# A change to a kernel

A Trainium2 kernel in Tile. Each change is traced through the code before it is run; then its result is given, and at the end why.

## The inputs

From the reference program:

~~~python
D_MODEL = 1024
BATCH = 1
SEQ = 512
DEPTH = 1
CHUNK = 64
CONV_WIDTH = 31
CONV_DIM = D_MODEL
RWKV_DIM = D_MODEL
RWKV_HEAD = 64
RWKV_HEADS = RWKV_DIM // RWKV_HEAD
DECAY_LORA = 64
AAA_LORA = 64
GATE_LORA = 128
D_FF = 4 * D_MODEL
N_BRANCH = 2
RMS_EPS = 1e-6
LN_EPS = 1e-5
GN_EPS = 64e-5
RWKV_COLS = 3 * RWKV_DIM + DECAY_LORA + AAA_LORA + GATE_LORA
IN_COLS = 2 * CONV_DIM + RWKV_COLS + N_BRANCH * D_MODEL
kernel_name = 'hybrid_conformer_rwkv7_adaln_block'
_first_inputs = setup_inputs
_narrow_inputs = setup_inputs
~~~

The reference program's inputs, by name, type and shape:

~~~text
x: float32 [1, 512, 1024]
c: float32 [1, 1024]
w_ada: float32 [1, 1024, 6144]
b_ada: float32 [1, 6144]
g_norm1: float32 [1, 1024]
w_in: float32 [1, 1024, 7424]
conv_w: float32 [1, 31, 1024]
conv_b: float32 [1, 1024]
conv_ln_g: float32 [1, 1024]
conv_ln_b: float32 [1, 1024]
w_conv_pw: float32 [1, 1024, 1024]
b_conv_pw: float32 [1, 1024]
rwkv_mix: float32 [1, 3328]
rwkv_w0: float32 [1, 1024]
rwkv_w2: float32 [1, 64, 1024]
rwkv_a0: float32 [1, 1024]
rwkv_a2: float32 [1, 64, 1024]
rwkv_g2: float32 [1, 128, 1024]
rwkv_k_k: float32 [1, 1024]
rwkv_k_a: float32 [1, 1024]
rwkv_r_k: float32 [1, 16, 64]
rwkv_gn_g: float32 [1, 1024]
rwkv_gn_b: float32 [1, 1024]
w_rwkv_o: float32 [1, 1024, 1024]
w_out: float32 [1, 1024, 1024]
g_norm2: float32 [1, 1024]
w_ff1: float32 [1, 1024, 4096]
w_ff2: float32 [1, 4096, 1024]
g_final: float32 [1024]
~~~

## The kernel

This version passes the check below.

~~~python
from contextlib import ExitStack
import concourse.bass as bass
import concourse.tile as tile
from concourse import mybir
from concourse._compat import with_exitstack
F32 = mybir.dt.float32
F32R = mybir.dt.float32r
AF = mybir.ActivationFunctionType
ALU = mybir.AluOpType
AX = mybir.AxisListType
PSUM = bass.MemoryType.PSUM
P = 128
T = 512
D = 1024
KC = 8
C = 64
NCH = 8
TAPS = 31
PAD = TAPS - 1
KAPPA = 0.6065306597126334
VEC = {}
_n = 0
for _name, _w in (
    ("c", 8), ("b_ada", 48), ("g_norm1", 8), ("conv_b", 8), ("ln_g", 8), ("ln_b", 8), ("b_pw", 8),
    ("mix", 26), ("w0", 8), ("a0", 8), ("k_k", 8), ("k_a", 8), ("r_k", 8), ("gn_g", 8), ("gn_b", 8),
    ("g_norm2", 8), ("g_final", 8), ("conv_w", 8 * TAPS),
):
    VEC[_name] = (_n, _w)
    _n += _w
NVEC = _n
CST = {}
_n = 0
for _name, _w in (("ident", 128), ("gmask", 128), ("blk", 128), ("ones", 128), ("blk32", 32), ("e32", 128),
                  ("cmask", 512), ("sel4", 1)):
    CST[_name] = (_n, _w)
    _n += _w
NCST = _n
@with_exitstack
def tile_block(ctx: ExitStack, tc: tile.TileContext, xT, vec, cst, x0, w_ada, w_in, w2a2, g2w,
               w_pw, w_o, w_out, w_ff1, w_ff2, out, dbg=None):
    nc = tc.nc
    sb = ctx.enter_context(tc.tile_pool(name="sb", bufs=1))
    pools = {}
    ps = ctx.enter_context(tc.tile_pool(name="ps", bufs=1, space=PSUM))
    dve, act, pool, pe = nc.vector, nc.scalar, nc.gpsimd, nc.tensor
    cnt = [0]
    def nm(s):
        cnt[0] += 1
        return f"{s}{cnt[0]}"
    def t2k(shape=(P, T), dt=F32, tag="t2k", bufs=9):
        return sb.tile(list(shape), dt, name=nm(tag), tag=tag, bufs=bufs)
    def b8(dt=F32, shape=(P, 4, T)):
        return sb.tile(list(shape), dt, name=nm("b8"), tag="b8", bufs=8)
    def g8(dt=F32, shape=(P, 4, T)):
        return pools["B"].tile(list(shape), dt, name=nm("g8"), tag="g8", bufs=8)
    def psum(tag, bufs, shape=(P, T)):
        return ps.tile(list(shape), F32, name=nm(tag), tag=tag, bufs=bufs)
    def pmisc(shape=(P, T)):
        return psum("misc", 2, shape)
    vt = sb.tile([P, NVEC], F32, name="vt")
    nc.sync.dma_start(vt, vec)
    ct = sb.tile([P, NCST], F32, name="ct")
    nc.scalar.dma_start(ct, cst)
    def V(name, j=0, w=1):
        o = VEC[name][0] + j
        return vt[:, o:o + w]
    def K(name):
        o, w = CST[name]
        return ct[:, o:o + w]
    ident, gmask, blk, ones, blk32, e32, sel4 = (K(n) for n in ("ident", "gmask", "blk", "ones", "blk32", "e32", "sel4"))
    cols = sb.tile([P, 136], F32, name="cols")
    ada = cols[:, 0:48]
    mix1 = cols[:, 48:74]
    ka1 = cols[:, 74:82]
    G1 = cols[:, 82:90]
    G2 = cols[:, 90:98]
    eps = cols[:, 98:101]
    csil = cols[:, 104:112]
    for i, e in enumerate((1e-6, 1e-5, 64e-5)):
        pool.memset(eps[:, i:i + 1], e)
    act.activation(csil, V("c", 0, 8), AF.Silu)
    cs32 = sb.tile([P, KC, 32], F32, name="cs32")
    dve.tensor_copy(cs32, csil.unsqueeze(2).to_broadcast([P, KC, 32]))
    dve.tensor_scalar(mix1, V("mix", 0, 26), -1.0, 1.0, ALU.mult, ALU.add)
    dve.tensor_scalar(ka1, V("k_a", 0, 8), -1.0, 1.0, ALU.mult, ALU.add)
    def ada_part(m, half, src):
        pa = pmisc()
        for j in range(4):
            for kc in range(KC):
                q = kc % 4
                pe.matmul(pa[32 * q:32 * q + 32, j * P:(j + 1) * P], cs32[:, kc, :], src(kc, j),
                          start=kc < 4, stop=kc >= 4, tile_position=(0, 32 * q))
        row = t2k()
        act.copy(row, pa)
        pc = pmisc((P, 4))
        for j in range(4):
            pe.matmul(pc[:, j:j + 1], row[:, j * P:(j + 1) * P], sel4, start=True, stop=True)
        o = m * 8 + half * 4
        dve.tensor_tensor(ada[:, o:o + 4], pc, V("b_ada", o, 4), ALU.add)
    xt = []
    for i in range(2):
        xb = b8()
        nc.sync.dma_start(xb, xT[i * 512:(i + 1) * 512].rearrange("(k p) t -> p k t", p=P))
        xt.append(xb)
    for m in (1, 0):
        for half in range(2):
            ch = []
            for i in range(2):
                wa = b8(shape=(P, KC, 256))
                c0 = m * D + half * 512 + i * 256
                eng = nc.sync if i == 0 else nc.scalar
                eng.dma_start(wa, w_ada[:, c0:c0 + 256].rearrange("(k p) c -> p k c", p=P))
                ch.append(wa)
            ada_part(m, half, lambda kc, j: ch[j // 2][:, kc, (j % 2) * P:(j % 2) * P + P])
    dve.scalar_tensor_tensor(G1, ada[:, 8:16], 1.0, V("g_norm1", 0, 8), ALU.add, ALU.mult)
    def rms(src):
        pss = psum("ch", 2)
        for kc in range(KC):
            sq = t2k()
            act.activation(sq, src(kc), AF.Square)
            pe.matmul(pss, ones, sq, start=kc == 0, stop=kc == KC - 1)
        rt = t2k()
        act.activation(rt, pss, AF.Sqrt, scale=1.0 / D, bias=eps[:, 0:1])
        rs = t2k()
        dve.reciprocal(rs, rt)
        return rs
    def pair(al=None):
        t = [(al or b8)(F32R) for _ in range(2)]
        return lambda kc: t[kc // 4][:, kc % 4, :]
    def modulate(src, G, shift):
        rs = rms(src)
        H, L = pair(), pair()
        for kc in range(KC):
            t = t2k()
            dve.scalar_tensor_tensor(t, src(kc), G[:, kc:kc + 1], rs, ALU.mult, ALU.mult)
            act.activation(H(kc), t, AF.Identity, bias=shift[:, kc:kc + 1])
            dve.scalar_tensor_tensor(L(kc), t, shift[:, kc:kc + 1], H(kc), ALU.add, ALU.subtract)
        return H, L
    hH, hL = modulate(lambda kc: xt[kc // 4][:, kc % 4, :], G1, ada[:, 0:8])
    def dense(src, r0, c0, aH, aL, eng=None):
        raw = sb.tile([P, KC, P], F32, name=nm("raw"), tag="raw", bufs=3)
        nc.sync.dma_start(raw, src[r0:r0 + D, c0:c0 + P].rearrange("(k p) c -> p k c", p=P))
        wH = sb.tile([P, KC, P], F32R, name=nm("wH"), tag="wH", bufs=2)
        wL = sb.tile([P, KC, P], F32R, name=nm("wL"), tag="wL", bufs=2)
        act.copy(wH, raw)
        (eng or pool).tensor_tensor(wL, raw, wH, ALU.subtract)
        acc = psum("mm", 2)
        for kc in range(KC):
            pe.matmul(acc, wH[:, kc, :], aH(kc), start=kc == 0, stop=False)
            pe.matmul(acc, wH[:, kc, :], aL(kc), start=False, stop=False)
            pe.matmul(acc, wL[:, kc, :], aH(kc), start=False, stop=kc == KC - 1)
        return acc
    def w_in_block(c0):
        return dense(w_in, 0, c0, hH, hL)
    def shifted(acc, dst, j):
        act.activation(dst, acc, AF.Copy, scale=mix1[:, j:j + 1])
        dve.scalar_tensor_tensor(dst[:, 1:T], acc[:, 0:T - 1], V("mix", j), dst[:, 1:T], ALU.mult, ALU.add)
    R0 = 2 * D
    xwa = sb.tile([P, T], F32, name="xwa")
    sgx = sb.tile([P, T], F32, name="sgx")
    shifted(w_in_block(R0 + 3 * D), xwa, 24)
    act.activation(xwa[0:64, :], xwa[0:64, :], AF.Tanh)
    shifted(w_in_block(R0 + 3 * D + P), sgx, 25)
    act.activation(sgx, sgx, AF.Sigmoid)
    conv_out = [b8(), b8()]
    def conv_in(p):
        acc_b = w_in_block(D + p * P)
        sz = t2k()
        act.activation(sz, acc_b, AF.Sigmoid)
        z = sb.tile([P, PAD + T], F32, name=nm("z"), tag="z", bufs=3)
        pool.memset(z[:, 0:PAD], 0.0)
        acc_a = w_in_block(p * P)
        dve.tensor_tensor(z[:, PAD:], acc_a, sz, ALU.mult)
        return z
    def conv_taps(p, z):
        acc = psum("conv", 1)
        w = lambda j: V("conv_w", p * TAPS + j)
        act.activation(acc, z[:, 0:T], AF.Identity, scale=w(0), bias=V("conv_b", p))
        for j in range(1, TAPS):
            o = acc if j < TAPS - 1 else conv_out[p // 4][:, p % 4, :]
            dve.scalar_tensor_tensor(o, z[:, j:j + T], w(j), acc, ALU.mult, ALU.add)
    yo = [b8(), b8()]
    NB = 2
    def r3(ap):
        return ap.rearrange("p (c t) -> p c t", t=C)
    def atile(tag, shape, bufs=1):
        return pools["A"].tile(list(shape), F32, name=nm(tag), tag=tag, bufs=bufs)
    class Grp:
        pass
    def group_prep(g):
        G = Grp()
        G.AR = atile("AR", (P, NB, NCH, 2 * C))
        G.UV = atile("UV", (P, NB, NCH, 2, C))
        G.bkT = atile("bkT", (P, NB, NCH, 2, C))
        G.G = atile("G", (P, NB, 2, NCH, P))
        G.PC = atile("PC", (P, NB, NCH), 2)
        ks = []
        pss = pmisc()
        for b in range(NB):
            p = g * NB + b
            k = t2k()
            shifted(w_in_block(R0 + D + p * P), k, 8 + p)
            ks.append(k)
            sq = t2k()
            act.activation(sq, k, AF.Square, scale=V("k_k", p))
            pe.matmul(pss[32 * b:32 * b + 32, :], blk32, sq, start=True, stop=True, tile_position=(0, 32 * b))
        rn = t2k()
        act.activation(rn[0:64, :], pss[0:64, :], AF.Sqrt)
        dve.tensor_scalar(rn[0:64, :], rn[0:64, :], 1e-12, None, ALU.max)
        dve.reciprocal(rn[0:64, :], rn[0:64, :])
        for b in range(NB):
            p = g * NB + b
            k = ks[b]
            w2t = sb.tile([P, P], F32, name=nm("w2t"), tag="w2t", bufs=2)
            nc.sync.dma_start(w2t, w2a2[:, p * P:(p + 1) * P])
            pw = pmisc()
            pe.matmul(pw, w2t[0:64, :], xwa[0:64, :], start=True, stop=True)
            sg = t2k()
            act.activation(sg, pw, AF.Sigmoid, bias=V("w0", p))
            pa = pmisc()
            pe.matmul(pa, w2t[64:128, :], xwa[64:128, :], start=True, stop=True)
            a = t2k()
            act.activation(a, pa, AF.Sigmoid, bias=V("a0", p))
            cum = t2k()
            dve.tensor_tensor_scan(cum, K("cmask"), sg, 0.0, ALU.mult, ALU.add)
            Pt = atile("Pt", (P, NCH, C + 1), 2)
            pool.memset(Pt[:, :, 0:1], 1.0)
            act.activation(Pt[:, :, 1:], r3(cum), AF.Exp, scale=-KAPPA)
            pool.tensor_copy(G.PC[:, b, :], Pt[:, :, C])
            Pi = t2k()
            act.activation(Pi, cum, AF.Exp, scale=KAPPA)
            prn = pmisc()
            pe.matmul(prn, e32[32 * b:32 * b + 32, :], rn[32 * b:32 * b + 32, :], start=True, stop=True)
            kkn = t2k()
            dve.scalar_tensor_tensor(kkn, k, V("k_k", p), prn, ALU.mult, ALU.mult)
            dve.scalar_tensor_tensor(G.AR[:, b, :, 0:C], r3(kkn), -1.0, Pt[:, :, 0:C], ALU.mult, ALU.mult)
            BK = atile("BK", (P, NCH, 3 * C), 2)
            pool.tensor_tensor(kkn, kkn, a, ALU.mult)
            dve.tensor_tensor(BK[:, :, C:2 * C], r3(kkn), r3(Pi), ALU.mult)
            act.activation(a, a, AF.Identity, scale=V("k_a", p), bias=ka1[:, p:p + 1])
            kp = t2k()
            pool.tensor_tensor(kp, k, a, ALU.mult)
            dve.tensor_tensor(BK[:, :, 0:C], r3(kp), r3(Pi), ALU.mult)
            act.copy(BK[64:128, :, 2 * C:3 * C], BK[64:128, :, 0:C])
            for cq in range(2):
                pt = pmisc((P, 4, 2, C))
                for i in range(4):
                    pe.transpose(pt[:, i].rearrange("p e t -> p (e t)"), BK[:, cq * 4 + i, 0:2 * C], ident)
                cs = slice(cq * 4, cq * 4 + 4)
                act.copy(G.bkT[:, b, cs, 0, :], pt[:, :, 0, :])
                act.copy(G.bkT[0:64, b, cs, 1, :], pt[64:128, :, 1, :])
                act.copy(G.bkT[64:128, b, cs, 1, :], pt[0:64, :, 1, :])
            r = t2k()
            shifted(w_in_block(R0 + p * P), r, p)
            dve.tensor_tensor(G.AR[:, b, :, C:2 * C], r3(r), Pt[:, :, 1:], ALU.mult)
            for e in range(2):
                for cq in range(2):
                    pg = pmisc((P, 4, P))
                    for i in range(4):
                        c = cq * 4 + i
                        pe.matmul(pg[:, i, :], BK[64 * e:64 * e + 64, c, C * e:C * e + 2 * C],
                                  G.AR[64 * e:64 * e + 64, b, c, :], start=True, stop=True)
                    dve.tensor_tensor(G.G[:, b, e, cq * 4:cq * 4 + 4, :], pg,
                                      gmask.unsqueeze(1).to_broadcast([P, 4, P]), ALU.mult)
            dve.scalar_tensor_tensor(r, r, V("r_k", p), kp, ALU.mult, ALU.mult)
            pb = pmisc()
            pe.matmul(pb, blk, r, start=True, stop=True)
            v = t2k()
            shifted(w_in_block(R0 + 2 * D + p * P), v, 16 + p)
            dve.tensor_tensor(yo[p // 4][:, p % 4, :], pb, v, ALU.mult)
            pv = pmisc((P, 4, 2, C))
            for i in range(4):
                pe.transpose(pv[:, i].rearrange("p e t -> p (e t)"), v[:, i * P:(i + 1) * P], ident)
            for par in range(2):
                for e in range(2):
                    act.copy(G.UV[64 * e:64 * e + 64, b, par::2, e, :], pv[64 * par:64 * par + 64, :, e, :])
        return G
    def group_solve(G):
        U = NB * NCH
        AD = atile("s4", (P, 2, NB, NCH, 32), 2)
        for q in range(4):
            d, e = q % 2, 1 - q // 2
            for h in range(2):
                act.copy(AD[32 * q:32 * q + 32, h], G.G[32 * q:32 * q + 32, :, e, :, 32 * d:32 * d + 32])
        AT = atile("s4", (P, 32, 32), 2)
        dve.transpose(AT, AD.rearrange("p h b c t -> p t (h b c)"))
        X = atile("X", (P, 32, 16))
        nc.sync.dma_start(X, x0.rearrange("p (t c) -> p t c", c=16))
        tmp = atile("tm", (P, 144))
        for s in range(31):
            n, w = 31 - s, s // 2 + 1
            tv = tmp[:, 0:n * w].rearrange("p (t c) -> p t c", c=w)
            dve.tensor_tensor(tv, AT[:, s + 1:32, s].unsqueeze(2).to_broadcast([P, n, w]),
                              X[:, s, 0:w].unsqueeze(1).to_broadcast([P, n, w]), ALU.mult)
            dve.tensor_tensor(X[:, s + 1:32, 0:w], X[:, s + 1:32, 0:w], tv, ALU.add)
        Xf = atile("s4", (P, 32, 16, 2), 2)
        act.copy(Xf[:, :, :, 0], X)
        dve.stream_shuffle(Xf[:, :, :, 1], X, [(i + 16) % 32 for i in range(32)])
        Xv = Xf.rearrange("p t c h -> p t (c h)")
        T1 = atile("s4", (P, 32, 32), 2)
        dve.transpose(T1.rearrange("p u c -> p c u"), Xv.rearrange("p t c -> p c t"))
        TT = atile("TT", (P, 32, 32))
        G.solved = dve.transpose(TT.rearrange("p u t -> p t u"), Xv)
        for q in range(4):
            d, e = q % 2, 1 - q // 2
            act.copy(G.G[32 * q:32 * q + 32, :, e, :, 32 * d:32 * d + 32],
                     TT[32 * q:32 * q + 32, 0:U, :].rearrange("p (b c) t -> p b c t", b=NB))
        W = atile("s4", (P, U, 32), 2)
        pw = pmisc((P, U, 32))
        px = pmisc((P, NB, NCH, 32))
        for lo in (0, 64):
            e = 1 - lo // 64
            for u in range(U):
                pe.matmul(pw[lo + 32:lo + 64, u, :], G.G[lo:lo + 32, u // NCH, e, u % NCH, 32:64], T1[lo:lo + 32, u, :],
                          start=True, stop=True, tile_position=(lo, lo + 32))
            act.copy(W[lo + 32:lo + 64], pw[lo + 32:lo + 64])
            for u in range(U):
                pe.matmul(px[lo:lo + 32, u // NCH, u % NCH, :], W[lo + 32:lo + 64, u, :], TT[lo + 32:lo + 64, u, :],
                          start=True, stop=True, tile_position=(lo + 32, lo))
            act.copy(G.G[lo:lo + 32, :, e, :, 32:64], px[lo:lo + 32])
    def group_chain(G):
        Y = atile("Yt", (P, NCH, NB, C))
        S = None
        heads = [(b, e) for b in range(NB) for e in range(2)]
        for c in range(NCH):
            pf = psum("ch", 2, (P, NB, C))
            for b, e in heads:
                lo, ot = 64 * e, 64 * (1 - e)
                if S is not None:
                    pe.matmul(pf[ot:ot + 64, b, :], G.AR[lo:lo + 64, b, c, 0:C], S[lo:lo + 64, b, :],
                              start=True, stop=False)
                pe.matmul(pf[ot:ot + 64, b, :], G.G[lo:lo + 64, b, e, c, 0:C], G.UV[lo:lo + 64, b, c, e, :],
                          start=S is None, stop=True)
            Fs = atile("F", (P, NB, C), 2)
            act.copy(Fs, pf)
            pu = psum("ch", 2, (P, NB, C))
            for b, e in heads:
                ot = 64 * (1 - e)
                pe.matmul(pu[ot:ot + 64, b, :], G.G[ot:ot + 64, b, e, c, 0:C], Fs[ot:ot + 64, b, :],
                          start=True, stop=True)
            act.copy(G.UV[64:128, :, c, 0, :], pu[64:128])
            dve.tensor_copy(G.UV[0:64, :, c, 1, :], pu[0:64])
            if c < NCH - 1:
                pn = psum("ch", 2, (P, NB, C))
                for b, e in heads:
                    lo = 64 * e
                    pe.matmul(pn[lo:lo + 64, b, :], G.bkT[:, b, c, e, :], G.UV[:, b, c, e, :], start=True, stop=True)
                Sn = atile("S", (P, NB, C), 2)
                pcb = G.PC[:, :, c].unsqueeze(2).to_broadcast([P, NB, C])
                if S is None:
                    dve.tensor_tensor(Sn, pn, pcb, ALU.mult)
                else:
                    sp = atile("sp", (P, NB, C))
                    dve.tensor_tensor(sp, pn, S, ALU.add)
                    dve.tensor_tensor(Sn, sp, pcb, ALU.mult)
            if c % 2 == 0:
                py = psum("Y", 1, (P, 2, NB, C))
            for b, e in heads:
                lo = 64 * e
                o = py[lo:lo + 64, c % 2, b, :]
                if S is not None:
                    pe.matmul(o, G.AR[lo:lo + 64, b, c, C:2 * C], S[lo:lo + 64, b, :], start=True, stop=False)
                pe.matmul(o, G.G[:, b, e, c, C:2 * C], G.UV[:, b, c, e, :], start=S is None, stop=True)
            if c % 2 == 1:
                act.copy(Y[:, c - 1:c + 1], py)
            if c < NCH - 1:
                S = Sn
        return Y
    def group_post(g, Y):
        N = NCH * NB
        Yv = Y.rearrange("p c b i -> p (c b) i")
        st = atile("st", (P, 4, N))
        dve.reduce_sum(st[:, 0, :], Yv, AX.X)
        dve.tensor_scalar(st[:, 0, :], st[:, 0, :], 1.0 / C, None, ALU.mult)
        dve.tensor_tensor(Yv, Yv, st[:, 0, :].unsqueeze(2).to_broadcast([P, N, C]), ALU.subtract)
        sq = atile("s4", (P, N, C), 2)
        act.activation(sq, Yv, AF.Square)
        dve.reduce_sum(st[:, 1, :], sq, AX.X)
        act.activation(st[:, 2, :], st[:, 1, :], AF.Sqrt, scale=1.0 / C, bias=eps[:, 2:3])
        dve.reciprocal(st[:, 3, :], st[:, 2, :])
        dve.tensor_tensor(Yv, Yv, st[:, 3, :].unsqueeze(2).to_broadcast([P, N, C]), ALU.mult)
        for b in range(NB):
            p = g * NB + b
            o = yo[p // 4][:, p % 4, :]
            pt = pmisc()
            for c in range(NCH):
                for lo in (0, 64):
                    pe.matmul(pt[lo:lo + 64, c * C:(c + 1) * C], Y[lo:lo + 64, c, b, :], ident[lo:lo + 64, lo:lo + 64],
                              start=True, stop=True)
            dve.scalar_tensor_tensor(o, pt, V("gn_g", p), o, ALU.mult, ALU.add)
            g2t = sb.tile([P, P], F32, name=nm("g2t"), tag="g2t", bufs=2)
            nc.sync.dma_start(g2t, g2w[:, p * P:(p + 1) * P])
            pg = pmisc()
            pe.matmul(pg, g2t, sgx, start=True, stop=True)
            dve.scalar_tensor_tensor(o, o, V("gn_b", p), pg, ALU.add, ALU.mult)
    def ada_late(m, half):
        ch = []
        for j in range(4):
            wa = sb.tile([P, KC, P], F32, name=nm("raw"), tag="raw", bufs=3)
            c0 = m * D + half * 512 + j * P
            nc.sync.dma_start(wa, w_ada[:, c0:c0 + P].rearrange("(k p) c -> p k c", p=P))
            ch.append(wa)
        ada_part(m, half, lambda kc, j: ch[j][:, kc, :])
    stA = ExitStack()
    pools["A"] = stA.enter_context(tc.tile_pool(name="rwkv", bufs=1))
    late = [(m, h) for m in (4, 3, 2, 5) for h in range(2)]
    GT0 = R0 + 3 * D + 2 * P
    dram = ctx.enter_context(tc.tile_pool(name="dram", bufs=1, space=bass.MemoryType.DRAM))
    gate_d = [dram.tile([P, T], F32, name=f"gate{j}", tag=f"gate{j}") for j in range(16)]
    def gate_in(j):
        t = t2k()
        act.activation(t, w_in_block(GT0 + j * P), AF.Sigmoid)
        nc.sync.dma_start(gate_d[j], t)
    def gate_out(j):
        t = t2k()
        nc.sync.dma_start(t, gate_d[j])
        return t
    INS = lambda i: getattr(i, "inst", getattr(i, "ins", i))
    conv_sched = [[1, 2], [3, 4], [5, 6], [7]]
    gate_sched = [range(0, 3), range(3, 6), range(6, 10), range(10, 16)]
    zs = {0: conv_in(0)}
    prev = None
    for g in range(4):
        G = group_prep(g)
        if prev is not None:
            group_post(g - 1, prev)
        group_solve(G)
        prev = group_chain(G)
        for p in ([0] if g == 0 else []) + conv_sched[g]:
            if p:
                zs[p] = conv_in(p)
            with tc.issue_after(INS(G.solved)):
                conv_taps(p, zs[p])
        for j in gate_sched[g]:
            gate_in(j)
        for i in range(2):
            ada_late(*late[g * 2 + i])
    group_post(3, prev)
    stA.close()
    pools["B"] = ctx.enter_context(tc.tile_pool(name="late", bufs=1))
    co = lambda j: conv_out[j // 4][:, j % 4, :]
    pm = psum("ch", 2)
    for j in range(KC):
        pe.matmul(pm, ones, co(j), start=j == 0, stop=j == KC - 1)
    mean = t2k()
    act.activation(mean, pm, AF.Copy, scale=1.0 / D)
    pvv = psum("ch", 2)
    for j in range(KC):
        dve.tensor_tensor(co(j), co(j), mean, ALU.subtract)
        sq = t2k()
        act.activation(sq, co(j), AF.Square)
        pe.matmul(pvv, ones, sq, start=j == 0, stop=j == KC - 1)
    rt = t2k()
    act.activation(rt, pvv, AF.Sqrt, scale=1.0 / D, bias=eps[:, 1:2])
    lrs = t2k()
    dve.reciprocal(lrs, rt)
    cH, cL = pair(), pair()
    for j in range(KC):
        dve.tensor_tensor(co(j), co(j), lrs, ALU.mult)
        act.activation(co(j), co(j), AF.Silu, scale=V("ln_g", j), bias=V("ln_b", j))
        act.copy(cH(j), co(j))
        pool.tensor_tensor(cL(j), co(j), cH(j), ALU.subtract)
    yH, yL = pair(g8), pair(g8)
    for j in range(KC):
        o = yo[j // 4][:, j % 4, :]
        act.copy(yH(j), o)
        dve.tensor_tensor(yL(j), o, yH(j), ALU.subtract)
    grt = [g8(), g8()]
    gr = lambda j: grt[j // 4][:, j % 4, :]
    for j in range(KC):
        acc = dense(w_o, 0, j * P, yH, yL)
        gt = gate_out(8 + j)
        dve.tensor_tensor(gr(j), acc, gt, ALU.mult)
    mH, mL = pair(), pair()
    for j in range(KC):
        acc = dense(w_pw, 0, j * P, cH, cL)
        gt = gate_out(j)
        dve.scalar_tensor_tensor(gt, acc, V("b_pw", j), gt, ALU.add, ALU.mult)
        dve.tensor_tensor(gt, gt, gr(j), ALU.add)
        act.copy(mH(j), gt)
        dve.tensor_tensor(mL(j), gt, mH(j), ALU.subtract)
    x1t = [g8(), g8()]
    x1 = lambda j: x1t[j // 4][:, j % 4, :]
    for i in range(2):
        nc.scalar.dma_start(x1t[i], xT[i * 512:(i + 1) * 512].rearrange("(k p) t -> p k t", p=P))
    for j in range(KC):
        acc = dense(w_out, 0, j * P, mH, mL)
        dve.scalar_tensor_tensor(x1(j), acc, ada[:, 16 + j:17 + j], x1(j), ALU.mult, ALU.add)
    dve.scalar_tensor_tensor(G2, ada[:, 32:40], 1.0, V("g_norm2", 0, 8), ALU.add, ALU.mult)
    h2H, h2L = modulate(x1, G2, ada[:, 24:32])
    for g in range(4):
        al = g8 if g % 2 == 0 else b8
        rH, rL = pair(al), pair(al)
        for f in range(8):
            acc = dense(w_ff1, 0, (g * 8 + f) * P, h2H, h2L)
            t = t2k()
            act.activation(t, acc, AF.Relu)
            dve.tensor_tensor(t, t, t, ALU.mult)
            act.copy(rH(f), t)
            dve.tensor_tensor(rL(f), t, rH(f), ALU.subtract)
        for j in range(KC):
            acc = dense(w_ff2, g * D, j * P, rH, rL)
            dve.scalar_tensor_tensor(x1(j), acc, ada[:, 40 + j:41 + j], x1(j), ALU.mult, ALU.add)
    rs = rms(x1)
    for j in range(KC):
        y = t2k()
        dve.scalar_tensor_tensor(y, x1(j), V("g_final", j), rs, ALU.mult, ALU.mult)
        nc.sync.dma_start(out[j * P:(j + 1) * P, :], y)
_INS = ["xT", "vec", "cst", "x0", "w_ada", "w_in", "w2a2", "g2w", "w_pw", "w_o", "w_out", "w_ff1", "w_ff2"]
def _consts():
    import numpy as np
    c = np.zeros((P, NCST), np.float32)
    def put(name, a):
        o, w = CST[name]
        c[:, o:o + w] = a
    i = np.arange(P)
    put("ident", np.eye(P, dtype=np.float32))
    s, t = (i % 64)[:, None], (i % 64)[None, :]
    put("gmask", np.where((i < 64)[None, :], t > s, t >= s))
    put("blk", (i // 64)[:, None] == (i // 64)[None, :])
    put("ones", 1.0)
    put("blk32", (i // 64)[:, None] == (np.arange(32) // 16)[None, :])
    put("e32", (i % 32)[:, None] == (16 * (i // 64))[None, :])
    put("cmask", (np.arange(512) % 64 != 0)[None, :])
    put("sel4", (i % 32 == 0)[:, None])
    tt, cc = np.arange(32)[None, :, None], np.arange(16)[None, None, :]
    return c, (tt == 2 * cc + (i % 32 // 16)[:, None, None]).reshape(P, 512).astype(np.float32)
def _layout(inputs):
    import numpy as np
    def col(a):
        return np.asarray(a).reshape(-1, P).T
    I = {k: np.asarray(v) for k, v in inputs.items()}
    parts = {
        "c": col(I["c"]), "b_ada": col(I["b_ada"]), "g_norm1": col(I["g_norm1"]), "conv_b": col(I["conv_b"]),
        "ln_g": col(I["conv_ln_g"]), "ln_b": col(I["conv_ln_b"]), "b_pw": col(I["b_conv_pw"]),
        "mix": col(I["rwkv_mix"]), "w0": col(I["rwkv_w0"]), "a0": col(I["rwkv_a0"]), "k_k": col(I["rwkv_k_k"]),
        "k_a": col(I["rwkv_k_a"]), "r_k": col(I["rwkv_r_k"]), "gn_g": col(I["rwkv_gn_g"]), "gn_b": col(I["rwkv_gn_b"]),
        "g_norm2": col(I["g_norm2"]), "g_final": col(I["g_final"]),
        "conv_w": I["conv_w"].reshape(TAPS, 8, P).transpose(2, 1, 0).reshape(P, 8 * TAPS),
    }
    return {
        "xT": I["x"][0].T, "vec": np.concatenate([parts[n] for n in VEC], axis=1), "cst": _consts()[0], "x0": _consts()[1],
        "w_ada": I["w_ada"][0], "w_in": I["w_in"][0],
        "w2a2": np.concatenate([I["rwkv_w2"][0], I["rwkv_a2"][0]], axis=0), "g2w": I["rwkv_g2"][0],
        "w_pw": I["w_conv_pw"][0], "w_o": I["w_rwkv_o"][0], "w_out": I["w_out"][0],
        "w_ff1": I["w_ff1"][0], "w_ff2": I["w_ff2"][0],
    }
def kernel(**inputs):
    import numpy as np
    import concourse.bacc as bacc
    from concourse.bass_utils import run_bass_kernel_spmd
    nc = bacc.Bacc("TRN2", target_bir_lowering=False, num_devices=1)
    laid = _layout(inputs)
    arrays, args = {}, []
    for name in _INS:
        a = np.ascontiguousarray(laid[name])
        arrays[f"in_{name}_dram"] = a
        args.append(nc.dram_tensor(f"in_{name}_dram", a.shape, mybir.dt.from_np(a.dtype), kind="ExternalInput").ap())
    args.append(nc.dram_tensor("out_0_dram", (D, T), F32, kind="ExternalOutput").ap())
    with tile.TileContext(nc) as tc:
        tile_block(tc, *args)
    r = run_bass_kernel_spmd(nc, [arrays], core_ids=[0])
    return np.ascontiguousarray(r.results[0]["out_0_dram"].T)[None]
~~~

## The check

Each version is built for the chip and then run in the instruction-level simulator with its race detector on. The run must end, and the outputs must be finite and agree with the reference within bounds. A version can fail by a data race, a semaphore race, a deadlock, NaN or inf, wrong values, a read of memory that it has not written, or a refusal by the build. The simulator fills memory that was never written with NaN and refuses most reads of bytes that still belong to an earlier tile. Tile gives a tile its slot at its first write; tiles of one tag take their slots in the order in which the code first writes them, while other ready work may be reordered; a deadlock over slots is found when the kernel is built.

## Change 1, to the kernel above

~~~diff
--- before.py
+++ after.py
@@ -30,8 +30,8 @@
 NVEC = _n
 CST = {}
 _n = 0
-for _name, _w in (("ident", 128), ("gmask", 128), ("blk", 128), ("ones", 128), ("blk32", 32), ("e32", 128),
-                  ("cmask", 512), ("sel4", 1)):
+for _name, _w in (("ident", 128), ("gmask", 128), ("blk", 128), ("ones", 128), ("blk32", 32), ("e4", 512),
+                  ("cmask", 512)):
     CST[_name] = (_n, _w)
     _n += _w
 NCST = _n
@@ -47,10 +47,10 @@
     def nm(s):
         cnt[0] += 1
         return f"{s}{cnt[0]}"
-    def t2k(shape=(P, T), dt=F32, tag="t2k", bufs=9):
+    def t2k(shape=(P, T), dt=F32, tag="t2k", bufs=15):
         return sb.tile(list(shape), dt, name=nm(tag), tag=tag, bufs=bufs)
     def b8(dt=F32, shape=(P, 4, T)):
-        return sb.tile(list(shape), dt, name=nm("b8"), tag="b8", bufs=8)
+        return sb.tile(list(shape), dt, name=nm("b8"), tag="b8", bufs=6)
     def g8(dt=F32, shape=(P, 4, T)):
         return pools["B"].tile(list(shape), dt, name=nm("g8"), tag="g8", bufs=8)
     def psum(tag, bufs, shape=(P, T)):
@@ -60,14 +60,14 @@
     vt = sb.tile([P, NVEC], F32, name="vt")
     nc.sync.dma_start(vt, vec)
     ct = sb.tile([P, NCST], F32, name="ct")
-    nc.scalar.dma_start(ct, cst)
     def V(name, j=0, w=1):
         o = VEC[name][0] + j
         return vt[:, o:o + w]
     def K(name):
         o, w = CST[name]
         return ct[:, o:o + w]
-    ident, gmask, blk, ones, blk32, e32, sel4 = (K(n) for n in ("ident", "gmask", "blk", "ones", "blk32", "e32", "sel4"))
+    ident, gmask, blk, ones, blk32 = (K(n) for n in ("ident", "gmask", "blk", "ones", "blk32"))
+    e4 = K("e4").rearrange("p (q c) -> p q c", c=P)
     cols = sb.tile([P, 136], F32, name="cols")
     ada = cols[:, 0:48]
     mix1 = cols[:, 48:74]
@@ -78,65 +78,79 @@
     csil = cols[:, 104:112]
     for i, e in enumerate((1e-6, 1e-5, 64e-5)):
         pool.memset(eps[:, i:i + 1], e)
-    act.activation(csil, V("c", 0, 8), AF.Silu)
-    cs32 = sb.tile([P, KC, 32], F32, name="cs32")
-    dve.tensor_copy(cs32, csil.unsqueeze(2).to_broadcast([P, KC, 32]))
     dve.tensor_scalar(mix1, V("mix", 0, 26), -1.0, 1.0, ALU.mult, ALU.add)
     dve.tensor_scalar(ka1, V("k_a", 0, 8), -1.0, 1.0, ALU.mult, ALU.add)
-    def ada_part(m, half, src):
-        pa = pmisc()
-        for j in range(4):
-            for kc in range(KC):
-                q = kc % 4
-                pe.matmul(pa[32 * q:32 * q + 32, j * P:(j + 1) * P], cs32[:, kc, :], src(kc, j),
-                          start=kc < 4, stop=kc >= 4, tile_position=(0, 32 * q))
-        row = t2k()
-        act.copy(row, pa)
+    act.activation(csil, V("c", 0, 8), AF.Silu)
+    def ada_part(m, half, pieces, alloc):
+        c0 = m * D + half * 512
+        acc = t2k()
+        kc = 0
+        for n in pieces:
+            wa = alloc(n)
+            nc.sync.dma_start(wa, w_ada[kc * P:(kc + n) * P, c0:c0 + 512].rearrange("(k p) c -> p k c", p=P))
+            for i in range(n):
+                if kc == 0:
+                    dve.tensor_scalar(acc, wa[:, i, :], csil[:, 0:1], None, ALU.mult)
+                else:
+                    dve.scalar_tensor_tensor(acc, wa[:, i, :], csil[:, kc:kc + 1], acc, ALU.mult, ALU.add)
+                kc += 1
         pc = pmisc((P, 4))
         for j in range(4):
-            pe.matmul(pc[:, j:j + 1], row[:, j * P:(j + 1) * P], sel4, start=True, stop=True)
+            pe.matmul(pc[:, j:j + 1], acc[:, j * P:(j + 1) * P], ones[:, 0:1], start=True, stop=True)
         o = m * 8 + half * 4
         dve.tensor_tensor(ada[:, o:o + 4], pc, V("b_ada", o, 4), ALU.add)
+    def rms_sum(src, ssum, kc, eng):
+        if kc == 0:
+            act.activation(ssum, src, AF.Square)
+        else:
+            sq = t2k()
+            act.activation(sq, src, AF.Square)
+            eng.tensor_tensor(ssum, ssum, sq, ALU.add)
+    def bcast_rows(dst, rows):
+        for q in range(4):
+            pe.matmul(dst[:, q * P:(q + 1) * P], e4[:, q, :], rows, start=True, stop=True)
+    def rms_finish(ssum, ei):
+        pq = pmisc((P, P))
+        for q in range(4):
+            pe.matmul(pq[32 * q:32 * q + 32, :], ones[:, 0:32], ssum[:, q * P:(q + 1) * P], start=True, stop=True,
+                      tile_position=(0, 32 * q))
+        rt = t2k((P, P))
+        act.activation(rt, pq, AF.Sqrt, scale=1.0 / D, bias=eps[:, ei:ei + 1])
+        rs = t2k((P, P))
+        dve.reciprocal(rs, rt)
+        pr = pmisc()
+        bcast_rows(pr, rs)
+        return pr
+    def pair(al=None):
+        t = [(al or b8)(F32R) for _ in range(2)]
+        return lambda kc: t[kc // 4][:, kc % 4, :]
     xt = []
     for i in range(2):
         xb = b8()
         nc.sync.dma_start(xb, xT[i * 512:(i + 1) * 512].rearrange("(k p) t -> p k t", p=P))
         xt.append(xb)
-    for m in (1, 0):
-        for half in range(2):
-            ch = []
-            for i in range(2):
-                wa = b8(shape=(P, KC, 256))
-                c0 = m * D + half * 512 + i * 256
-                eng = nc.sync if i == 0 else nc.scalar
-                eng.dma_start(wa, w_ada[:, c0:c0 + 256].rearrange("(k p) c -> p k c", p=P))
-                ch.append(wa)
-            ada_part(m, half, lambda kc, j: ch[j // 2][:, kc, (j % 2) * P:(j % 2) * P + P])
+    x0f = lambda kc: xt[kc // 4][:, kc % 4, :]
+    nc.sync.dma_start(ct, cst)
+    ssum = t2k()
+    for kc in range(KC):
+        rms_sum(x0f(kc), ssum, kc, pool)
+    pr = rms_finish(ssum, 0)
+    rs = t2k()
+    act.copy(rs, pr)
+    for kc in range(KC):
+        pool.tensor_tensor(x0f(kc), x0f(kc), rs, ALU.mult)
+    b8n = lambda n: b8(shape=(P, n, 512))
+    ada_part(1, 0, (4, 4), b8n)
+    ada_part(1, 1, (4, 4), b8n)
     dve.scalar_tensor_tensor(G1, ada[:, 8:16], 1.0, V("g_norm1", 0, 8), ALU.add, ALU.mult)
-    def rms(src):
-        pss = psum("ch", 2)
-        for kc in range(KC):
-            sq = t2k()
-            act.activation(sq, src(kc), AF.Square)
-            pe.matmul(pss, ones, sq, start=kc == 0, stop=kc == KC - 1)
-        rt = t2k()
-        act.activation(rt, pss, AF.Sqrt, scale=1.0 / D, bias=eps[:, 0:1])
-        rs = t2k()
-        dve.reciprocal(rs, rt)
-        return rs
-    def pair(al=None):
-        t = [(al or b8)(F32R) for _ in range(2)]
-        return lambda kc: t[kc // 4][:, kc % 4, :]
-    def modulate(src, G, shift):
-        rs = rms(src)
-        H, L = pair(), pair()
-        for kc in range(KC):
-            t = t2k()
-            dve.scalar_tensor_tensor(t, src(kc), G[:, kc:kc + 1], rs, ALU.mult, ALU.mult)
-            act.activation(H(kc), t, AF.Identity, bias=shift[:, kc:kc + 1])
-            dve.scalar_tensor_tensor(L(kc), t, shift[:, kc:kc + 1], H(kc), ALU.add, ALU.subtract)
-        return H, L
-    hH, hL = modulate(lambda kc: xt[kc // 4][:, kc % 4, :], G1, ada[:, 0:8])
+    ada_part(0, 0, (4, 4), b8n)
+    ada_part(0, 1, (4, 2, 2), b8n)
+    hH, hL = pair(), pair()
+    for kc in range(KC):
+        t = t2k()
+        dve.tensor_scalar(t, x0f(kc), G1[:, kc:kc + 1], ada[:, kc:kc + 1], ALU.mult, ALU.add)
+        act.copy(hH(kc), t)
+        (dve if kc % 3 else pool).tensor_tensor(hL(kc), t, hH(kc), ALU.subtract)
     def dense(src, r0, c0, aH, aL, eng=None):
         raw = sb.tile([P, KC, P], F32, name=nm("raw"), tag="raw", bufs=3)
         nc.sync.dma_start(raw, src[r0:r0 + D, c0:c0 + P].rearrange("(k p) c -> p k c", p=P))
@@ -162,7 +176,9 @@
     act.activation(xwa[0:64, :], xwa[0:64, :], AF.Tanh)
     shifted(w_in_block(R0 + 3 * D + P), sgx, 25)
     act.activation(sgx, sgx, AF.Sigmoid)
-    conv_out = [b8(), b8()]
+    csum = sb.tile([P, T], F32, name="csum")
+    dram = ctx.enter_context(tc.tile_pool(name="dram", bufs=1, space=bass.MemoryType.DRAM))
+    conv_d = dram.tile([D, T], F32, name="conv_d")
     def conv_in(p):
         acc_b = w_in_block(D + p * P)
         sz = t2k()
@@ -176,9 +192,12 @@
         acc = psum("conv", 1)
         w = lambda j: V("conv_w", p * TAPS + j)
         act.activation(acc, z[:, 0:T], AF.Identity, scale=w(0), bias=V("conv_b", p))
+        o = csum if p == 0 else t2k()
         for j in range(1, TAPS):
-            o = acc if j < TAPS - 1 else conv_out[p // 4][:, p % 4, :]
-            dve.scalar_tensor_tensor(o, z[:, j:j + T], w(j), acc, ALU.mult, ALU.add)
+            dve.scalar_tensor_tensor(acc if j < TAPS - 1 else o, z[:, j:j + T], w(j), acc, ALU.mult, ALU.add)
+        nc.sync.dma_start(conv_d[p * P:(p + 1) * P, :], o)
+        if p:
+            pool.tensor_tensor(csum, csum, o, ALU.add)
     yo = [b8(), b8()]
     NB = 2
     def r3(ap):
@@ -195,7 +214,7 @@
         G.G = atile("G", (P, NB, 2, NCH, P))
         G.PC = atile("PC", (P, NB, NCH), 2)
         ks = []
-        pss = pmisc()
+        pss = pmisc((P, NB, P))
         for b in range(NB):
             p = g * NB + b
             k = t2k()
@@ -203,11 +222,13 @@
             ks.append(k)
             sq = t2k()
             act.activation(sq, k, AF.Square, scale=V("k_k", p))
-            pe.matmul(pss[32 * b:32 * b + 32, :], blk32, sq, start=True, stop=True, tile_position=(0, 32 * b))
-        rn = t2k()
-        act.activation(rn[0:64, :], pss[0:64, :], AF.Sqrt)
-        dve.tensor_scalar(rn[0:64, :], rn[0:64, :], 1e-12, None, ALU.max)
-        dve.reciprocal(rn[0:64, :], rn[0:64, :])
+            for q in range(4):
+                pe.matmul(pss[32 * q:32 * q + 32, b, :], blk32, sq[:, q * P:(q + 1) * P], start=True, stop=True,
+                          tile_position=(0, 32 * q))
+        rn = t2k((P, NB, P))
+        act.activation(rn, pss, AF.Sqrt)
+        dve.tensor_scalar(rn, rn, 1e-12, None, ALU.max)
+        dve.reciprocal(rn, rn)
         for b in range(NB):
             p = g * NB + b
             k = ks[b]
@@ -230,7 +251,7 @@
             Pi = t2k()
             act.activation(Pi, cum, AF.Exp, scale=KAPPA)
             prn = pmisc()
-            pe.matmul(prn, e32[32 * b:32 * b + 32, :], rn[32 * b:32 * b + 32, :], start=True, stop=True)
+            bcast_rows(prn, rn[:, b, :])
             kkn = t2k()
             dve.scalar_tensor_tensor(kkn, k, V("k_k", p), prn, ALU.mult, ALU.mult)
             dve.scalar_tensor_tensor(G.AR[:, b, :, 0:C], r3(kkn), -1.0, Pt[:, :, 0:C], ALU.mult, ALU.mult)
@@ -393,19 +414,9 @@
             pg = pmisc()
             pe.matmul(pg, g2t, sgx, start=True, stop=True)
             dve.scalar_tensor_tensor(o, o, V("gn_b", p), pg, ALU.add, ALU.mult)
-    def ada_late(m, half):
-        ch = []
-        for j in range(4):
-            wa = sb.tile([P, KC, P], F32, name=nm("raw"), tag="raw", bufs=3)
-            c0 = m * D + half * 512 + j * P
-            nc.sync.dma_start(wa, w_ada[:, c0:c0 + P].rearrange("(k p) c -> p k c", p=P))
-            ch.append(wa)
-        ada_part(m, half, lambda kc, j: ch[j][:, kc, :])
     stA = ExitStack()
     pools["A"] = stA.enter_context(tc.tile_pool(name="rwkv", bufs=1))
-    late = [(m, h) for m in (4, 3, 2, 5) for h in range(2)]
     GT0 = R0 + 3 * D + 2 * P
-    dram = ctx.enter_context(tc.tile_pool(name="dram", bufs=1, space=bass.MemoryType.DRAM))
     gate_d = [dram.tile([P, T], F32, name=f"gate{j}", tag=f"gate{j}") for j in range(16)]
     def gate_in(j):
         t = t2k()
@@ -433,34 +444,33 @@
                 conv_taps(p, zs[p])
         for j in gate_sched[g]:
             gate_in(j)
-        for i in range(2):
-            ada_late(*late[g * 2 + i])
     group_post(3, prev)
     stA.close()
     pools["B"] = ctx.enter_context(tc.tile_pool(name="late", bufs=1))
-    co = lambda j: conv_out[j // 4][:, j % 4, :]
+    cot = [b8(), b8()]
+    co = lambda j: cot[j // 4][:, j % 4, :]
+    for i in range(2):
+        nc.sync.dma_start(cot[i], conv_d[i * 512:(i + 1) * 512].rearrange("(k p) t -> p k t", p=P))
     pm = psum("ch", 2)
-    for j in range(KC):
-        pe.matmul(pm, ones, co(j), start=j == 0, stop=j == KC - 1)
+    pe.matmul(pm, ones, csum, start=True, stop=True)
     mean = t2k()
     act.activation(mean, pm, AF.Copy, scale=1.0 / D)
-    pvv = psum("ch", 2)
+    vsum = t2k()
     for j in range(KC):
         dve.tensor_tensor(co(j), co(j), mean, ALU.subtract)
-        sq = t2k()
-        act.activation(sq, co(j), AF.Square)
-        pe.matmul(pvv, ones, sq, start=j == 0, stop=j == KC - 1)
-    rt = t2k()
-    act.activation(rt, pvv, AF.Sqrt, scale=1.0 / D, bias=eps[:, 1:2])
-    lrs = t2k()
-    dve.reciprocal(lrs, rt)
-    cH, cL = pair(), pair()
-    for j in range(KC):
-        dve.tensor_tensor(co(j), co(j), lrs, ALU.mult)
+        rms_sum(co(j), vsum, j, pool)
+    plr = rms_finish(vsum, 1)
+    cH, cL = pair(g8), pair(g8)
+    for j in range(KC):
+        dve.tensor_tensor(co(j), co(j), plr, ALU.mult)
         act.activation(co(j), co(j), AF.Silu, scale=V("ln_g", j), bias=V("ln_b", j))
         act.copy(cH(j), co(j))
-        pool.tensor_tensor(cL(j), co(j), cH(j), ALU.subtract)
-    yH, yL = pair(g8), pair(g8)
+        dve.tensor_tensor(cL(j), co(j), cH(j), ALU.subtract)
+    adan = lambda n: pools["B"].tile([P, n, 512], F32, name=nm("adaw"), tag="adaw", bufs=2)
+    for m in (2, 4, 3):
+        for half in range(2):
+            ada_part(m, half, (2, 2, 2, 2), adan)
+    yH, yL = pair(b8), pair(g8)
     for j in range(KC):
         o = yo[j // 4][:, j % 4, :]
         act.copy(yH(j), o)
@@ -479,17 +489,28 @@
         dve.tensor_tensor(gt, gt, gr(j), ALU.add)
         act.copy(mH(j), gt)
         dve.tensor_tensor(mL(j), gt, mH(j), ALU.subtract)
-    x1t = [g8(), g8()]
+    x1t = [b8(), b8()]
     x1 = lambda j: x1t[j // 4][:, j % 4, :]
     for i in range(2):
         nc.scalar.dma_start(x1t[i], xT[i * 512:(i + 1) * 512].rearrange("(k p) t -> p k t", p=P))
+    ssum = t2k()
     for j in range(KC):
         acc = dense(w_out, 0, j * P, mH, mL)
         dve.scalar_tensor_tensor(x1(j), acc, ada[:, 16 + j:17 + j], x1(j), ALU.mult, ALU.add)
+        rms_sum(x1(j), ssum, j, dve)
     dve.scalar_tensor_tensor(G2, ada[:, 32:40], 1.0, V("g_norm2", 0, 8), ALU.add, ALU.mult)
-    h2H, h2L = modulate(x1, G2, ada[:, 24:32])
+    pr = rms_finish(ssum, 0)
+    h2H, h2L = pair(), pair()
+    for kc in range(KC):
+        t = t2k()
+        dve.scalar_tensor_tensor(t, x1(kc), G2[:, kc:kc + 1], pr, ALU.mult, ALU.mult)
+        act.activation(h2H(kc), t, AF.Identity, bias=ada[:, 24 + kc:25 + kc])
+        dve.scalar_tensor_tensor(h2L(kc), t, ada[:, 24 + kc:25 + kc], h2H(kc), ALU.add, ALU.subtract)
+    for half in range(2):
+        ada_part(5, half, (2, 2, 2, 2), adan)
+    ssum = t2k()
     for g in range(4):
-        al = g8 if g % 2 == 0 else b8
+        al = g8
         rH, rL = pair(al), pair(al)
         for f in range(8):
             acc = dense(w_ff1, 0, (g * 8 + f) * P, h2H, h2L)
@@ -501,10 +522,12 @@
         for j in range(KC):
             acc = dense(w_ff2, g * D, j * P, rH, rL)
             dve.scalar_tensor_tensor(x1(j), acc, ada[:, 40 + j:41 + j], x1(j), ALU.mult, ALU.add)
-    rs = rms(x1)
+            if g == 3:
+                rms_sum(x1(j), ssum, j, dve)
+    pr = rms_finish(ssum, 0)
     for j in range(KC):
         y = t2k()
-        dve.scalar_tensor_tensor(y, x1(j), V("g_final", j), rs, ALU.mult, ALU.mult)
+        dve.scalar_tensor_tensor(y, x1(j), V("g_final", j), pr, ALU.mult, ALU.mult)
         nc.sync.dma_start(out[j * P:(j + 1) * P, :], y)
 _INS = ["xT", "vec", "cst", "x0", "w_ada", "w_in", "w2a2", "g2w", "w_pw", "w_o", "w_out", "w_ff1", "w_ff2"]
 def _consts():
@@ -520,9 +543,9 @@
     put("blk", (i // 64)[:, None] == (i // 64)[None, :])
     put("ones", 1.0)
     put("blk32", (i // 64)[:, None] == (np.arange(32) // 16)[None, :])
-    put("e32", (i % 32)[:, None] == (16 * (i // 64))[None, :])
+    q = np.arange(4)
+    put("e4", (i[:, None, None] == 32 * q[None, :, None] + 16 * (i // 64)[None, None, :]).reshape(P, 512))
     put("cmask", (np.arange(512) % 64 != 0)[None, :])
-    put("sel4", (i % 32 == 0)[:, None])
     tt, cc = np.arange(32)[None, :, None], np.arange(16)[None, None, :]
     return c, (tt == 2 * cc + (i % 32 // 16)[:, None, None]).reshape(P, 512).astype(np.float32)
 def _layout(inputs):
~~~

### Trace

1. Hunks in order.
- CST: `e32`, `sel4` out, `e4` (512 columns) in.
- `t2k` bufs 9→15, `b8` bufs 8→6.
- `ct` load moves later; `e4` viewed [P,4,128].
- `ada_part` accumulates on VectorE, then four column matmuls with `ones[:, 0:1]`. New `rms_sum`, `bcast_rows`, `rms_finish` (result in PSUM tag "misc", 2 slots). x scaled in place; first modulate inlined.
- `conv_out` replaced by `csum` and DRAM `conv_d`.
- `pss`, `rn` become [P,NB,128]; `prn` through `bcast_rows`.
- `ada_late` removed.
- Late phase: `cot` (b8), `cH`,`cL` (g8), `yH` (b8), `yL` (g8), `x1t` (b8), tag "adaw", all ff pairs on g8.
- `_consts`: `e4`.

2. `ct`. Is it read before the moved load? First readers are `ones` and `e4` in `rms_finish(ssum, 0)`, traced after `nc.sync.dma_start(ct, cst)`. The earlier lines do not read `ct`.

3. b8, prologue, 6 slots. First writes: xt0, xt1, then wa tiles 2+2+2+3. Each wa is released after its VectorE reads, which need only `csil`. Four slots rotate. `hH`,`hL`: hH0, hL0 at kc=0, hH1, hL1 at kc=4; with xt0, xt1 that is 6. xt0 frees after kc=3, xt1 after kc=7. `yo[0]`, `yo[1]` take these. The RWKV phase holds hH×2, hL×2, yo×2 = 6, and nothing else asks for b8, because `conv_out` is gone.

4. b8, late phase. hH, hL are last read in `gate_in(15)`, all before `cot`.
- cot0, cot1 + yo×2 = 4. cot frees after the cH/cL loop.
- yH0, yH1: at most 6, with cot independent of yH. yo frees after the yH/yL loop; yH after the `w_o` loop.
- mH×2, mL×2 = 4, x1t×2 = 6. In code order the `x1t` DMAs follow all m writes; yH's release needs only the `w_o` loop.
- h2H0, h2L0 need m slots, freed by the `w_out` loop, which does not depend on h2. x1t×2 + h2×4 = 6, held to the end of ff. No further b8 request, since `al = g8`.
No cycle forms.

5. g8, 8 slots. cH×2, cL×2, yL×2, grt×2 = 8 exactly. yL frees after `w_o`; c and gr after `w_pw`. ff: four tiles per g, two generations fit. g=2 waits on g=0's `w_ff2` reads, traced earlier.

6. PSUM banks: misc 2, ch 2, mm 2, conv 1, Y 1 = 8, unchanged. Does a long-lived `rms_finish` result block misc? pq takes one slot, pr the other. First pr frees at `act.copy(rs, pr)`. `plr` lives through the cH loop, with no misc request inside; the following `pc` tiles use the other slot. Second pr likewise, before `ada_part(5, ...)`. In `group_prep`, `pss` frees at `act.activation(rn, pss, AF.Sqrt)`, before `pw`, `pa`.

7. t2k. Long-lived: ks×2, rn, ssum or vsum, acc. The old peak fitted 9; 15 covers it. The last `ssum` is first written at g=3, j=0 by `rms_sum`'s kc==0 branch.

8. SBUF, bytes per partition. Growth against the passing version: t2k +6×2048 = +12288; b8 −2×8192 = −16384; `csum` +2048; `ct` 1185→1568 columns, +1532; `cs32` −1024. Net −1540 in `sb`, so the RWKV phase shrinks. Late phase: vt 402×4 = 1608, ct 6272, cols 544, t2k 30720, b8 49152, raw 12288, wH+wL 16384, xwa+sgx+csum 6144, z 3×2168 = 6504, w2t+g2t 2048: about 131,700. Pool "late": 65536 + 2×4096 = 73728. Total about 205,400 against about 208 KiB; margin about 7.4 KiB.

9. Matmul flags. `pss[32q:32q+32, b, :]`, b=0 then b=1, each `start=True, stop=True`. The Trainium skill, "PSUM — Partial Sum Buffer", states that a first matmul clears written-bits, not data, over bank × quadrant. Nothing accumulates, so b=0's columns 0:128 survive b=1's start. The same holds for `bcast_rows` (four column blocks), `pq` (four quadrants) and `pc`. Tile position (0, 32q) matches operands at partition 0 and output at 32q; all four are column tiles of one row tile. All 128 partitions of pq and pss are written before the full read.

10. Values of the broadcast. `e4[i,q,c] = (i == 32q + 16(c//64))`. `bcast_rows` gives dst[c, 128q+t] = rows[32q + 16(c//64), t]. For pss: partition 32q+m holds the sum over channels with p//64 == m//16 for token 128q+t. So c=10, q=2 reads row 64 (head 0), c=100, q=3 reads row 112 (head 1). Correct per head and token. For pq all 32 rows of quadrant q are the full sum, so either row serves.

11. ada. acc[p, c] = Σ_kc w_ada[128kc+p, c0+c]·csil[p, kc]; `csil[p,kc]` is c[128kc+p] after Silu. The matmul with lhsT `acc[:, 128j:128j+128]` and a ones column sums over p, giving ada[:, o+j]. Pieces (4,4), (4,2,2), (2,2,2,2) each total 8. Who writes each slice before its read? 8:16 before G1; 0:8 before the hH loop; m=2,4,3 (16:24, 32:40, 24:32) before `w_out`, G2, h2; m=5 (40:48) before `w_ff2`. Tag b8 takes [P,2,512] within its 8192-byte slot.

12. First modulate: x·rs in place, then `·G1 + shift` by `tensor_scalar` with two fp32 pointer scalars. Same formula as before. The residual reloads `xT` into `x1t`, so the in-place scaling is harmless. `pool.tensor_tensor(hL, t, hH)` has the operand types of `wL, raw, wH`, all in SBUF.

13. GpSimd and PSUM. pool reads `rs` (SBUF copy), `ssum`, `sq`, `csum`, `o`: none in PSUM. VectorE ops with `plr` or `pr` have one PSUM input each. ScalarE does not read `plr` or the later `pr`.

14. Conv. p=0: j=30 writes `csum`; the DMA to `conv_d[0:128]` reads it; p=1's `pool.tensor_tensor(csum, csum, o)` overwrites it. This write-after-read is on a pool tile, so Tile's access history orders it. `conv_d` is a pool tile too; eight row blocks (p=0..7) are written before the two loads into `cot`. The "DMA: Bandwidth & Descriptors" page of the Trainium skill warns that one queue does not order a read after a write; the wait comes from the tile dependency on `conv_d`. Mean = ones·csum/D; variance sums squares of centred `co(j)`, eps index 1. Both match the old lines.

15. RMS: `ssum` at j=0 is Square of x1(0) after its update; at g=3 each x1(j) is final when squared. eps index 0 in both.

16. Weighing. No certain fault was found. Tightest points: b8 at exactly 6 and g8 at exactly 8, each traced without a cycle; in the late phase, the 7.4 KiB margin. The riskiest new access is the `csum` overwrite against the in-flight store, ordered because `csum = sb.tile([P, T], F32, name="csum")` is a tracked tile. Residual risk is a slot deadlock or space refusal at build. The version should pass.

Verdict before the run: it passes the check (chance of passing: 77 in 100).

### Result

The version passed the check.

## Why change 1 passed

A near version deadlocked:

~~~text
DeadlockException: Deadlock detected!
Tile b81108_6990 (needed by I-7171, InstTensorCopy from kernel.py::520) is waiting for a slot of tag 'b8' of pool 'sb' (bufs=6); all of that tag's slots are held by b81006_6358, b81007_6359, b81008_6360, b81009_6361, b81107_6989, b81109_6991.
Tile wH1160_7347 (needed by I-7349, InstTensorCopy from kernel.py::159) is waiting for a slot of tag 'wH' of pool 'sb' (bufs=2); all of that tag's slots are held by wH1152_7283, wH1156_7315.
Tile raw1171_7441 (needed by I-7442, InstDMACopy from kernel.py::156) is waiting for a slot of tag 'raw' of pool 'sb' (bufs=3); all of that tag's slots are held by raw1159_7345, raw1163_7377, raw1167_7409.
[cut]
~~~

From that version to this one:

~~~diff
--- before.py
+++ after.py
@@ -490,5 +490,5 @@
         act.copy(mH(j), gt)
         dve.tensor_tensor(mL(j), gt, mH(j), ALU.subtract)
-    x1t = [g8(), g8()]
+    x1t = [b8(), b8()]
     x1 = lambda j: x1t[j // 4][:, j % 4, :]
     for i in range(2):
@@ -511,5 +511,5 @@
     ssum = t2k()
     for g in range(4):
-        al = g8 if g % 2 == 0 else b8
+        al = g8
         rH, rL = pair(al), pair(al)
         for f in range(8):
~~~

The tightest place is tag `b8`, cut to `bufs=6`. The deciding rule comes from the code and the message: tiles of one tag that must be live together cannot outnumber its slots.

In the feed-forward loop, `h2H, h2L = pair(), pair()` hold four `b8` slots until the `w_ff1` matmuls of g=3, and `x1t = [b8(), b8()]` holds the other two. `al = g8` keeps all `rH`, `rL` tiles off `b8`. On `g8`, four tiles per g fit two generations in 8 slots.

The near version had `x1t` on `g8` and `al = g8 if g % 2 == 0 else b8`, so g=1 needed 4 + 4 = 8 `b8` slots of 6. The code makes 8 + 12 + 1 + 4 + 40 + 32 = 97 `nm` calls between the last `h2` tile and the first `rH` tile of g=1, which is the gap from 1009 to 1107. So b81006 to b81009 are the `h2` tiles, b81107 and b81109 the first halves of `rH` and `rL`, and the waiting b81108 the second half of `rH`, first written at f=4 by `act.copy(rH(f), t)`, the line 520 that the message names. The first halves are released only after the `w_ff2` matmuls, which need `rH(4)` to `rH(7)`. The `h2` tiles are released later still. By the same count, wH1152 and wH1156 are the `w_ff2` weights of j=0 and j=1 at g=1, held until those matmuls, so the `wH` and `raw` waits queue behind this stall.

The original kernel has the same alternating line. There `bufs=8` and `x1t` on `g8` gave exactly 8. The deadlock is found at build, so no program results.

The trace in hindsight. Step 4 decided it: "x1t×2 + h2×4 = 6 … No further b8 request, since `al = g8`".

Step 8 is false at "vt 402×4 = 1608". `NVEC` is 442, so 1768 bytes. The `sb` sum is 131,824, the total 205,552 and the late phase's margin about 7,300 bytes (about 7.1 KiB, not "7.4 KiB") before padding. Step 16 repeats the wrong margin.

Step 7 guessed ("15 covers it") without counting, step 12 leaned on the passing code, and step 14 rested on Tile's unprinted tracking. Step 16 called the `csum` overwrite the riskiest new access, and it rightly listed `b8` at exactly 6 among the tightest points, which is where the near version broke.

The pass settles the slot and space doubts at build. It settles the `csum` and `conv_d` ordering in the simulator only; on the chip, not run.

To carry over. When a change lowers a tag's `bufs` or moves tiles between tags, count phase by phase the tiles of that tag that must be live together, including every branch of an allocator choice such as `al`. Check that a tag's slots are not all held by tiles whose last read depends on a tile still waiting for a slot.
